# A change to a kernel

A Trainium2 kernel in raw Bass. Each change is traced through the code before it is run; then its result is given, and at the end why.

## The inputs

From the reference program:

~~~python
D_MODEL = 1024
BATCH = 1
SEQ = 256
DEPTH = 2
N_MIXERS = 4
PLE_DIM = 256
EPS = 1e-6
DSA_PATTERNS = ((128, 1), (512, 4), (2048, 16))
DSA_GROUPS = len(DSA_PATTERNS)
DSA_HEADS = 8
DSA_HEAD_DIM = D_MODEL // DSA_HEADS
DSA_IN = DSA_GROUPS * 3 * DSA_HEADS * DSA_HEAD_DIM
MLA_HEADS = D_MODEL // 64
MLA_Q_LORA = D_MODEL // 4
MLA_KV_LORA = D_MODEL // 8
MLA_NOPE = 64
MLA_ROPE = 32
MLA_V = 64
MLA_IN = MLA_Q_LORA + MLA_KV_LORA + MLA_ROPE
MLA_THETA = 10000.0
Q_BLOCK = 128
RET_HEADS = D_MODEL // 256
RET_QK = 256
RET_V = 512
RET_IN = RET_HEADS * (2 * RET_QK + 2 * RET_V)
RET_CHUNK = 128
RET_THETA = 10000.0
SSD_D_INNER = 2 * D_MODEL
SSD_HEAD_DIM = 64
SSD_HEADS = SSD_D_INNER // SSD_HEAD_DIM
SSD_GROUPS = 4
SSD_HEADS_PER_GROUP = SSD_HEADS // SSD_GROUPS
SSD_STATE = 128
SSD_CONV = 4
SSD_CONV_DIM = SSD_D_INNER + 2 * SSD_GROUPS * SSD_STATE
SSD_IN = SSD_D_INNER + SSD_CONV_DIM + SSD_HEADS
SSD_CHUNK = 128
MOE_GROUPS = 4
MOE_EXPERTS_PER_GROUP = 8
~~~

The reference program's inputs, by name, type and shape:

~~~text
x: float32 [1, 256, 1024]
p: float32 [2, 1, 256, 256]
norm_mix: float32 [2, 1024]
norm_moe: float32 [2, 1024]
norm_ple: float32 [2, 1024]
norm_final: float32 [1024]
dsa_w_in: float32 [1024, 9216]
dsa_w_out: float32 [1024, 1024]
mla_w_in: float32 [1024, 416]
mla_q_norm: float32 [256]
mla_w_qb: float32 [256, 1536]
mla_kv_norm: float32 [128]
mla_w_kvb: float32 [128, 2048]
mla_w_out: float32 [1024, 1024]
ret_w_in: float32 [1024, 6144]
ret_gn_w: float32 [2048]
ret_w_out: float32 [2048, 1024]
ssd_w_in: float32 [1024, 5152]
ssd_conv_w: float32 [4, 3072]
ssd_conv_b: float32 [3072]
ssd_dt_bias: float32 [32]
ssd_A_log: float32 [32]
ssd_D: float32 [32]
ssd_norm_w: float32 [2048]
ssd_w_out: float32 [2048, 1024]
moe_w_group: float32 [2, 1024, 4]
moe_b_group: float32 [2, 4]
moe_w_expert: float32 [2, 1024, 32]
moe_b_expert: float32 [2, 32]
moe_w_gate: float32 [2, 32, 1024, 512]
moe_w_up: float32 [2, 32, 1024, 512]
moe_w_down: float32 [2, 32, 512, 1024]
ple_w: float32 [2, 256, 1024]
ple_w_gate: float32 [2, 1024, 1024]
~~~

## The kernel

This version passes the check below. Parts that the changes do not touch are left out, as marked.

~~~python
from contextlib import ExitStack
import numpy as np
import concourse.bass as bass
from concourse import mybir
F32 = mybir.dt.float32
F32R = mybir.dt.float32r
I32 = mybir.dt.int32
U32 = mybir.dt.uint32
ALU = mybir.AluOpType
ACT = mybir.ActivationFunctionType
AX = mybir.AxisListType
P = 128
T = 256
TC = T // P
D = 1024
KD = D // P
EPS = 1e-6
BIG = 1.0e30
GROUPS, HEADS, DH = 3, 8, 128
PATTERNS = ((128, 1), (512, 4), (2048, 16))
DSA_SCALE = DH ** -0.5
MH, NOPE, ROPE, MV = 16, 64, 32, 64
QK = NOPE + ROPE
QL, KVL = 256, 128
MLA_IN = QL + KVL + ROPE
MLA_SCALE = QK ** -0.5
HALF = ROPE // 2
NG, EPG, NE, FF = 4, 8, 32, 512
NR = NG + NE
CW = 32
CAP = 32
GE = P // CW
NGRP = NE // GE
NSLOT = (NGRP + 1) * P
BODY = 8
ITERS = NE // BODY
PLE = 256
# ... lines 38 to 47 left out
class Tiles:
    DSA_OUT = 0
    MOE = [DSA_OUT + 2, 0]
    PLE = [MOE[0] + 3 * NE, 0]
    MLA = PLE[0] + 3
    MLA_OUT = MLA + 3
# ... lines 54 to 83 left out
C_ID, C_LOW, C_CAUSAL = 0, 128, 256
C_SLOPE = C_CAUSAL + 384
C_SLOT = C_SLOPE + GROUPS * HEADS
C_EID = C_SLOT + NGRP
# ... lines 88 to 121 left out
class Link:
    def __init__(self, eng, sem):
        self.eng, self.sem, self.n, self.base = eng, sem, 0, 0
    def __call__(self, ins):
        self.n += 1
        ins.then_inc(self.sem, 1)
        self.eng.wait_ge(self.sem, self.base + self.n)
    def enter(self, it, per):
        self.base, self.before, self.per = it * per, self.n, per
# ... lines 131 to 133 left out
def build(nc, x, out, consts, distances, gains, routers, rows, p_t, dsa_w_in, dsa_w_out, mla_w_in, mla_w_qb,
          mla_w_kvb, mla_w_out, moe_w_gate, moe_w_up, moe_w_down, ple_w, ple_w_gate):
    ctx = ExitStack()
    with ctx:
# ... lines 138 to 140 left out
        def S(name):
            if name not in sems:
                sems[name] = ctx.enter_context(nc.semaphore(name))
            return sems[name]
# ... lines 145 to 151 left out
        hs, hs_at = sb_at("hs", [P, TC, KD, P])
# ... lines 153 to 155 left out
        small = sb("small", [P, 256])
# ... lines 157 to 160 left out
        ps = ctx.enter_context(nc.psum_tensor("ps", [P, 8, 512], F32))
        ident = cst[:, C_ID:C_ID + P]
        def part(ap, at, *dims):
            n = 1
            for d in dims:
                n *= d
            v = ap[:, at:at + n]
            if len(dims) == 2:
                v = v.rearrange("p (a b) -> p a b", b=dims[1])
            elif len(dims) == 3:
                v = v.rearrange("p (a b c) -> p a b c", b=dims[1], c=dims[2])
            return v
        def scratch(at, *dims):
            return part(scr, at, *dims)
        def tile(t, k, n, at=0):
            return ring[:, Tiles.slot(t), :][:, at:at + k * n].rearrange("p (k n) -> p k n", n=n)
        landed = [S(f"landed_{s}") for s in range(RING)]
        landed_dsa = [S(f"landed_dsa_{s}") for s in range(2 * DTILES)]
        def wait_tile(eng, t, more=0):
            eng.wait_ge(landed[Tiles.slot(t)], 16 * (Tiles.fills(t) + more))
# ... lines 181 to 201 left out
        m_qT = scratch(0, MH, T)
        m_kT = scratch(4096, MH, T)
        m_q = scratch(8192, TC, MH * QK)
        m_pT = [scratch(8192, 2, 384), scratch(8960, 2, 384)]
        m_o = scratch(9728, KD, T)
        m_lat = scratch(11264, TC, MLA_IN)
        m_kr = scratch(12096, TC, QK)
        hs_flat = hs[:, :, :, :].rearrange("p c k t -> p (c k t)")
# ... lines 210 to 215 stand in the diff
        e_xT = [scratch(2304, KD, P), scratch(3328, KD, P)]
        e_wide = scratch(0, KD, 512)
        e_wide_d = scratch(0, FF // P, D)
# ... lines 219 to 237 left out
        r_b = scratch(12544 + KD * NR, 2 * NR)
        junk_d, junk_a = [scratch(1024 * c, 512) for c in range(TC)], [scratch(1024 * c + 512, 512) for c in range(TC)]
        f_gain = scratch(11272, D)
# ... lines 241 to 252 stand in the diff
        ev8 = part(small, 72, TC, 8)
        ngm = small[:, 88:90]
        gsum = small[:, 90:92]
        eg4 = small[:, 92:96]
        gif = small[:, 96:98]
        ef = part(small, 98, TC, 2)
        dif = small[:, 102:104]
        rr = part(small, 104, TC, 2)
        fits = part(small, 108, TC, 2)
        wgt = part(small, 112, TC, 2)
        wov = part(small, 116, TC, 2)
        slot_of = part(small, 120, TC, 2)
        cmax = small[:, 124:125]
# ... lines 266 to 272 stand in the diff
            v = ps[:, b, :]
            return v if not dims else part(v, 0, *dims)
        block = ctx.enter_context(nc.Block())
# ... lines 276 to 280 left out
        def _(sp):
# ... lines 282 to 285 left out
            def load(t, src, k, n):
                wait_free(t)
                sp.dma_start(tile(t, k, n), src).then_inc(landed[Tiles.slot(t)], 16)
# ... lines 289 to 334 left out
            def load_overflow(l):
                sp.wait_ge(S("flag_ready"), l + 1)
                count = sp.value_load(flag[0:1, l:l + 1], min_val=0, max_val=T)
                with sp.If(count > CAP):
                    sp.wait_ge(S("scattered"), (NGRP + 1) * (l + 1))
# ... lines 340 to 394 left out
        def _(act):
# ... lines 396 to 398 left out
            def square(i, c):
                wait_x(act, i, c, 1)
                act.activation(junk_a[c], x_sb[:, c, 512:D], ACT.Square, accum_out=ss[:, c, 1:2]).then_inc(S("sq_a"), 1)
            def scale(i, c):
                act.activation(hs[:, c, 4:8, :], x_sb[:, c, :].rearrange("p (t k) -> p k t", k=KD)[:, 4:8, :],
                               ACT.Copy, scale=rstd[:, c:c + 1]).then_inc(S("hs_a"), 1)
            def norm_together(i):
# ... lines 406 to 408 left out
                act.activation(root, root, ACT.Sqrt, scale=1.0 / D).then_inc(S("root_ready"), TC)
# ... lines 410 to 412 left out
            def norm_chunk(i, c):
                square(i, c)
                act.wait_ge(S("var_ready"), TC * i + c + 1)
                act.activation(root[:, c:c + 1], root[:, c:c + 1], ACT.Sqrt, scale=1.0 / D).then_inc(S("root_ready"), 1)
# ... lines 417 to 419 left out
            def high_qk(h, g, par, first=False):
# ... lines 421 to 424 left out
                act.copy(w_qk_hi[(GROUPS * par + g) % 2], w_qk[par][g]).then_inc(S("w_qk_high"), 1)
            def high_v(h, par, first=False):
# ... lines 427 to 429 left out
                act.copy(w_v_hi, w_v[par]).then_inc(S("w_v_high"), 1)
            def copy_qk(h, g, buf, first=False):
# ... lines 432 to 434 left out
                act.copy(a_qk[buf][:, g, :], bank(proj_bank(buf, g))).then_inc(S("qk_copied"), 1)
            def attend(h):
# ... lines 437 to 439 left out
                act.activation(s0, s0, ACT.Exp, bias=a_nmx[:, 0:1], scale=DSA_SCALE,
                               accum_out=a_den[:, 0:1]).then_inc(S("e_ready"), 1)
                act.activation(s1, s1, ACT.Exp, bias=a_nmx[:, 1:2], scale=DSA_SCALE,
                               accum_out=a_den[:, 1:2]).then_inc(S("e_ready"), 1)
            def copy_pT(h):
                for b in (0, 2):
                    act.wait_ge(S("pT_ready"), 3 * h + b + 1)
                    act.copy(a_pT[:, 3 * b:3 * b + 3, :], bank(5, 4, P)[:, 0:3, :]).then_inc(S("pT_copied_a"), 1)
# ... lines 448 to 468 left out
            for c in range(TC):
                act.wait_ge(S("hT_ready"), 2 * c + 2)
                act.copy(hT_hi[:, :, c * P:(c + 1) * P], hT[:, :, c * P:(c + 1) * P]).then_inc(S("hT_high"), 1)
# ... lines 472 to 489 left out
            def experts(l):
                for c in range(TC):
                    act.wait_ge(S("ngm_ready"), 2 * l + c + 1)
                    act.activation(eg4, r_lg[:, c, 0:NG], ACT.Exp, bias=ngm[:, c:c + 1],
                                   accum_out=gsum[:, c:c + 1]).then_inc(S("gsum_ready"), 1)
# ... lines 495 to 501 left out
                with act.Fori(0, ITERS) as it:
                    for i in range(BODY):
# ... lines 504 to 507 left out
                        if i % GE == 0:
                            grp = (NGRP + 1) * l + (BODY // GE) * it + i // GE
                            act.wait_ge(S("scattered"), grp + 1)
                        for q in (2, 3):
                            ins = act.copy(e_y[CW * (i % GE):CW * (i % GE) + CW, T * q:T * q + T],
                                           bank(6)[CW * q:CW * q + CW, 0:T])
                        ins.then_inc(S("y_copied_a"), 1)
# ... lines 515 to 523 left out
                act.wait_ge(S("scattered"), (NGRP + 1) * (l + 1))
                for c in range(TC):
                    act.copy(x_sb[:, c, 512:D], bank(2 * c + 1)).then_inc(S("y_taken_a"), 1)
            def ple(l):
                norm_together(3 * l + 2)
                table(ACT.Sigmoid)
                for c in range(TC):
# ... lines 531 to 534 left out
                    table(ACT.Sqrt)
                    norm_chunk(3 * l + 3, c)
            table(ACT.Sqrt)
            for c in range(TC):
                norm_chunk(1, c)
            experts(0)
# ... lines 541 to 553 stand in the diff
            for j in range(MH // 2):
                act.wait_ge(S("k_ready"), j + 1)
                act.copy(m_kT[0:NOPE, 2 * j:2 * j + 2, :], bank(3 + 4 * (j % 2), 2, T)[0:NOPE, :, :]).then_inc(S("k_copied"), 1)
            for j in range(MH // 2):
                if j % 2 == 1:
                    act.wait_ge(S("qT_ready"), j + 1)
                    act.copy(m_qT[0:QK, 2 * j:2 * j + 2, :], bank(6, 2, T)[0:QK, :, :]).then_inc(S("qT_copied_a"), 1)
            def m_exps(j):
                act.wait_ge(S("m_nmx"), j + 1)
# ... lines 563 to 579 stand in the diff
            experts(1)
            ple(1)
        @block.vector
        def _(dve):
            link = Link(dve, S("dve_link"))
            def square(i, c):
                wait_x(dve, i, c, 0)
                dve.tensor_tensor_reduce(out=junk_d[c], in0=x_sb[:, c, 0:512], in1=x_sb[:, c, 0:512], scale=1.0,
                                         scalar=0.0, op0=ALU.mult, op1=ALU.add,
                                         accum_out=ss[:, c, 0:1]).then_inc(S("sq_d"), 1)
            def roots(i, a, b):
                dve.wait_ge(S("sq_d"), TC * i + b)
                dve.wait_ge(S("sq_a"), TC * i + b)
                dve.scalar_tensor_tensor(out=root[:, a:b], in0=ss[:, a:b, 0], scalar=EPS * D, in1=ss[:, a:b, 1],
                                         op0=ALU.add, op1=ALU.add).then_inc(S("var_ready"), b - a)
                dve.wait_ge(S("root_ready"), TC * i + b)
                dve.reciprocal(rstd[:, a:b], root[:, a:b]).then_inc(S("rstd_ready"), b - a)
                dve.wait_ge(S("rstd_ready"), TC * i + b)
            def scale(i, c):
                dve.tensor_scalar(hs[:, c, 0:4, :], x_sb[:, c, :].rearrange("p (t k) -> p k t", k=KD)[:, 0:4, :],
                                  rstd[:, c:c + 1], None, ALU.mult).then_inc(S("hs_d"), 1)
            def gains_on(i, c):
# ... lines 602 to 604 left out
                for b in range(2):
                    dve.wait_ge(S("hT_turned"), 4 * i + 2 * c + b + 1)
                    dve.tensor_tensor(hT[:, 4 * b:4 * b + 4, c * P:(c + 1) * P], bank(4 + 2 * c + b, 4, P),
                                      gain[:, 4 * b:4 * b + 4].unsqueeze(2).to_broadcast([P, 4, P]),
                                      ALU.mult).then_inc(S("hT_ready"), 1)
# ... lines 610 to 631 left out
            def low_qk(h, g, par):
                dve.wait_ge(S("w_qk_high"), GROUPS * h + g + 1)
                dve.tensor_tensor(w_qk_lo[par][g], w_qk[par][g],
                                  w_qk_hi[(GROUPS * par + g) % 2].bitcast(F32), ALU.subtract).then_inc(S("w_qk_low"), 1)
            def low_v(h, par):
                dve.wait_ge(S("w_v_high"), h + 1)
                dve.tensor_tensor(w_v_lo[par], w_v[par], w_v_hi.bitcast(F32),
                                  ALU.subtract).then_inc(S("w_v_low"), 1)
            def copy_v(h, buf, first=False):
                for c in range(TC):
# ... lines 642 to 644 left out
                    dve.tensor_copy(a_v[buf][:, :, c * P:(c + 1) * P],
                                    bank(proj_bank(buf, GROUPS + c), 4, P)[:, 0:GROUPS, :]).then_inc(S("v_copied"), 1)
            def softmax_head(h):
                dve.wait_ge(S("s_ready"), h + 1)
                for g in range(GROUPS):
                    slope = cst[:, bass.ds(C_SLOPE + GROUPS * h + g, 1)]
                    src = bank(3)[:, 2 * P * g:2 * P * g + 2 * P] if g < 2 else bank(4)[:, 0:2 * P]
                    dve.scalar_tensor_tensor(out=a_s0[:, g, :], in0=a_dist[:, g, P:2 * P], scalar=slope,
                                             in1=bank(2)[:, P * g:P * g + P], op0=ALU.mult, op1=ALU.add)
                    ins = dve.scalar_tensor_tensor(out=a_s1[:, g, :], in0=a_dist[:, g, :], scalar=slope,
                                                   in1=src, op0=ALU.mult, op1=ALU.add)
                ins.then_inc(S("s_taken"), 1)
# ... lines 657 to 659 left out
                dve.tensor_scalar(a_nmx, a_mx, -DSA_SCALE, None, ALU.mult).then_inc(S("nmx_ready"), 1)
            def softmax_tail(h):
# ... lines 662 to 665 left out
                dve.tensor_scalar(s0, s0, a_den[:, 0:1], None, ALU.mult).then_inc(S("p_ready"), 1)
                dve.tensor_scalar(s1, s1, a_den[:, 1:2], None, ALU.mult).then_inc(S("p_ready"), 1)
# ... lines 668 to 681 left out
            for c in range(TC):
                dve.wait_ge(S("hT_high"), c + 1)
                dve.tensor_tensor(hT_lo[:, :, c * P:(c + 1) * P], hT[:, :, c * P:(c + 1) * P],
                                  hT_hi[:, :, c * P:(c + 1) * P].bitcast(F32), ALU.subtract).then_inc(S("hT_low"), 1)
# ... lines 686 to 704 left out
            def add_mixed(l):
                def add(c, n):
                    dve.wait_ge(S("mix_out"), 4 * l + 2 * c + n + 1)
                    x_half = x_sb[:, c, 512 * n:512 * n + 512]
                    dve.tensor_tensor(x_half, x_half, bank(2 * c + n), ALU.add).then_inc(S("x_added"), 1)
                return add
            def choose(l, c):
# ... lines 712 to 715 left out
                lg, bias = bank(4)[:, c * NR:(c + 1) * NR], r_b[:, l * NR:(l + 1) * NR]
# ... lines 717 to 719 left out
                dve.tensor_scalar(ngm[:, c:c + 1], gm8[:, c, 0:1], -1.0, None, ALU.mult).then_inc(S("ngm_ready"), 1)
# ... lines 721 to 729 left out
                for a, m in enumerate((r_m0, r_m1)):
                    ins = dve.tensor_scalar(m[:, c, :], cst[:, C_EID:C_EID + NE], ef[:, c, a:a + 1], None, ALU.is_equal)
                ins.then_inc(S("choice_ready"), 1)
# ... lines 733 to 736 left out
            def place(l, c):
                dve.wait_ge(S("choice_ready"), TC * l + c + 1)
                dve.wait_ge(S("ranks_ready"), TC * l + c + 1)
                for a, m in enumerate((r_m0, r_m1)):
                    ins = dve.tensor_tensor_reduce(out=r_junk[:, NE * a:NE * a + NE], in0=bank(5)[:, NE * c:NE * c + NE],
# ... lines 742 to 752 left out
            def weigh_choices(l):
                dve.wait_ge(S("dexp_ready"), l + 1)
                dve.wait_ge(S("gsum_ready"), 2 * l + 2)
                link(dve.scalar_tensor_tensor(out=den1, in0=dif, scalar=1.0, in1=gsum, op0=ALU.add, op1=ALU.mult))
                link(dve.reciprocal(w_in[:, :, 0], den1))
                link(dve.tensor_tensor(w_in[:, :, 1], w_in[:, :, 0], dif, ALU.mult))
                link(dve.tensor_tensor(wgt, w_in, fits, ALU.mult))
                dve.tensor_tensor(wov, w_in, wgt, ALU.subtract)
                link(dve.tensor_reduce(cmax[0:1, :], bank(5)[0:1, 2 * NE:3 * NE], AX.X, ALU.max))
                dve.tensor_copy(flag[0:1, l:l + 1], cmax[0:1, :]).then_inc(S("flag_ready"), 1)
                dve.wait_ge(S("flag_ready"), l + 1)
            def later_slots(l):
                for c in range(TC):
                    one_hot(c, P, NSLOT).then_inc(S("oneh_ready"), 1)
                for c in range(TC):
# ... lines 768 to 777 stand in the diff
                norm_staged(3 * l + 1, add_mixed(l), lambda: choose(l, 0), lambda: place(l, 0))
                choose(l, 1)
                dve.tensor_tensor(dif, ev8[:, :, 1], ev8[:, :, 0], ALU.subtract).then_inc(S("dif_ready"), 1)
# ... lines 781 to 787 stand in the diff
                    link.enter(it, 2 * BODY // GE)
                    for i in range(BODY):
                        e = NE * l + BODY * it + i
                        grp = (BODY // GE) * it + i // GE
                        dve.wait_ge(S("silu_ready"), e + 1)
                        dve.wait_ge(S("up_ready"), e + 1)
                        dve.tensor_tensor(e_h, e_sil, bank(5)[:, 0:P], ALU.mult).then_inc(S("h_ready"), 1)
# ... lines 795 to 797 left out
                        if i % GE == 0:
                            dve.wait_ge(S("scattered"), (NGRP + 1) * l + grp + 1)
                        for q in (0, 1):
                            ins = dve.tensor_copy(e_y[CW * (i % GE):CW * (i % GE) + CW, T * q:T * q + T],
                                                  bank(6)[CW * q:CW * q + CW, 0:T])
                        ins.then_inc(S("y_copied_d"), 1)
                        if i % GE in (1, 2):
                            take_gathered(l, grp + 1, i % GE - 1, (i // GE + 1) % 2)
                        if i % GE == 2:
# ... lines 807 to 811 left out
                            dve.tensor_tensor(e_sc, e_sc, e_sc2, ALU.add).then_inc(S("sc_ready"), 1)
                link.leave(ITERS)
                count = dve.value_load(flag[0:1, l:l + 1], min_val=0, max_val=T)
                with dve.If(count > CAP):
                    with dve.Fori(0, NE) as e:
                        for c in range(TC):
                            dve.wait_ge(S(f"o_silu{l}"), TC * e + c + 1)
                            dve.wait_ge(S(f"o_up{l}"), TC * e + c + 1)
                            dve.scalar_tensor_tensor(out=o_sil[:, c, :], in0=o_sil[:, c, :],
                                                     scalar=r_wo[:, c, bass.ds(e, 1)], in1=bank(6 + c),
                                                     op0=ALU.mult, op1=ALU.mult).then_inc(S(f"o_h{l}"), 1)
# ... lines 823 to 825 left out
                dve.wait_ge(S("scattered"), (NGRP + 1) * (l + 1))
                for c in range(TC):
                    dve.tensor_copy(x_sb[:, c, 0:512], bank(2 * c)).then_inc(S("y_taken_d"), 1)
            def add_ple(l):
                def add(c, n):
# ... lines 831 to 833 left out
                    link(dve.tensor_tensor(g, g, bank(2 * c + n), ALU.mult))
                    x_half = x_sb[:, c, 512 * n:512 * n + 512]
                    dve.tensor_tensor(x_half, x_half, g, ALU.add).then_inc(S("x_added"), 1)
                return add
# ... lines 838 to 871 stand in the diff
            for c in range(TC):
                if c == 1:
                    dve.wait_ge(S("q_copied_a"), 1)
                qh = m_q[:, c, :].rearrange("p (h n) -> p h n", n=QK)
                q1, q2 = qh[:, :, NOPE:NOPE + HALF], qh[:, :, NOPE + HALF:QK]
# ... lines 877 to 889 stand in the diff
                dve.tensor_copy(m_v[:, c, :], ps[:, b:b + 2, :].rearrange("p a b -> p (a b)")).then_inc(S("mv_copied"), 1)
            for j in range(0, MH // 2, 2):
                dve.wait_ge(S("qT_ready"), j + 1)
                dve.tensor_copy(m_qT[0:QK, 2 * j:2 * j + 2, :], bank(2, 2, T)[0:QK, :, :]).then_inc(S("qT_copied_d"), 1)
            causal = cst[:, C_CAUSAL:C_CAUSAL + 384].unsqueeze(1).to_broadcast([P, 2, 384])
            def m_scores(j):
# ... lines 896 to 910 stand in the diff
                    for c, (a, b) in enumerate(((0, P), (P, 3 * P))):
# ... lines 912 to 919 stand in the diff
            for c in range(TC):
                for n in range(2):
                    add(c, n)
# ... lines 923 to 927 left out
                dve.scalar_tensor_tensor(out=x_sb[:, c, :], in0=x_sb[:, c, :], scalar=rstd[:, c:c + 1], in1=f_gain,
                                         op0=ALU.mult, op1=ALU.mult).then_inc(S("final_ready"), 1)
        @block.tensor
        def _(pe):
# ... lines 932 to 943 left out
            def project_qk(h, g, buf, first=False):
# ... lines 945 to 950 left out
                for which in range(2):
                    cols = slice(which * DH, (which + 1) * DH)
# ... lines 953 to 976 left out
            def turn(h, first=False):
                pe.wait_ge(S("p_ready"), 2 * h + 2)
                for b in range(3):
# ... lines 980 to 983 left out
                    for g in range(GROUPS):
                        src = a_s0[:, g, :] if b == 0 else a_s1[:, g, (b - 1) * P:b * P]
# ... lines 986 to 1019 left out
            def mix_part(l, o, c, n, ks, last=True):
                t = (Tiles.DSA_OUT, Tiles.MLA_OUT)[l] + n
                for k in ks:
                    mm = pe.matmul(bank(2 * c + n), o[:, k, c * P:(c + 1) * P], tile(t, KD, 512)[:, k, :],
                                   start=(k == 0), stop=(k == KD - 1))
                if last:
                    mm.then_inc(S("mix_out"), 1)
# ... lines 1027 to 1030 left out
            pe.wait_ge(S("o_copied"), HEADS - 1)
            mix_part(0, a_o, 0, 0, range(KD - 1), last=False)
            turn(HEADS - 1)
# ... lines 1034 to 1043 stand in the diff
                i, o = 3 * l + 1, (a_o, m_o)[l]
                low = cst[:, C_LOW:C_LOW + P]
                all_ones = ones.to_broadcast([P, P])
# ... lines 1047 to 1061 left out
                def seed(c):
                    pe.wait_ge(S("x_added"), 8 * l + 2 * c + 2)
                    for n in range(2):
                        mm = pe.matmul(bank(2 * c + n), ident, x_sb[:, c, 512 * n:512 * n + 512], start=True, stop=True)
                    return mm
                for n in range(2):
                    mix_part(l, o, 0, n, [KD - 1])
                mix_part(l, o, 1, 0, range(KD))
                turn_rows(i, 0)
                mix_part(l, o, 1, 1, range(KD // 2), last=False)
                logits(0)
# ... lines 1073 to 1084 stand in the diff
                        col = (slot_of, wgt)[a // 2][:, c, a % 2:a % 2 + 1]
# ... lines 1086 to 1093 stand in the diff
                with pe.Fori(0, ITERS) as it:
                    for i in range(BODY):
                        e = NE * l + BODY * it + i
                        grp = (BODY // GE) * it + i // GE
                        t = base + 3 * i
                        more = (3 * BODY // RING) * it
                        xT = e_xT[(i // GE) % 2][:, :, CW * (i % GE):CW * (i % GE) + CW]
                        if i % GE == 0:
                            pe.wait_ge(S("xT_ready"), xt0 + 2 * grp + 2)
# ... lines 1103 to 1111 left out
                        pe.transpose(bank(5)[:, P:2 * P], e_h, ident).then_inc(S("hT_e"), 1)
# ... lines 1113 to 1120 left out
                        if i % GE in (1, 2):
                            pe.wait_ge(S("oneh_ready"), TC * (l + 1))
                            pe.wait_ge(S("xT_ready"), xt0 + 2 * grp + 2 + (i % GE - 1))
# ... lines 1124 to 1126 left out
                        if i % GE == GE - 1:
                            pe.wait_ge(S("sc_ready"), NGRP * l + grp + 1)
# ... lines 1129 to 1133 left out
                            mm.then_inc(S("scattered"), 1)
# ... lines 1135 to 1157 left out
            def ple(l):
# ... lines 1159 to 1170 left out
                for c in range(TC):
                    pe.wait_ge(S("hT_ready"), 4 * (3 * l + 2) + 2 * c + 2)
                    for n in range(2):
# ... lines 1174 to 1178 left out
                                           start=(k == 0), stop=(k == KD - 1))
                        mm.then_inc(S("pg_ready"), 1)
                        if l == 0 and c == 1 and n == 0:
# ... lines 1182 to 1187 stand in the diff
                    turn_rows(3, 1)
                pe.wait_ge(S("hT_ready"), 12 + 2 * c + 2)
                for k in range(KD):
# ... lines 1191 to 1215 stand in the diff
                if j >= 2:
                    pe.wait_ge(S("k_copied"), j - 1)
                for h2 in range(2):
                    mm = pe.matmul(bank(3 + 4 * (j % 2), 2, T)[0:NOPE, h2, :], kvb[:, 2 * j + h2, 0:NOPE], m_kvT,
                                   start=True, stop=True)
                mm.then_inc(S("k_ready"), 1)
            for c in range(TC):
                b = 4 if c == 0 else 0
                pe.wait_ge(S("q_copied_d" if c == 0 else "q_copied_a"), 1)
                for n in range(2):
# ... lines 1226 to 1232 stand in the diff
                for h2 in range(2):
                    for c in range(TC):
                        mm = pe.transpose(bank(6 if j % 2 else 2, 2, T)[0:QK, h2, c * P:(c + 1) * P],
                                          m_q[:, c, QK * (2 * j + h2):QK * (2 * j + h2) + QK], ident)
                mm.then_inc(S("qT_ready"), 1)
            pe.wait_ge(S("qT_copied_a"), MH // 4)
            pe.wait_ge(S("qT_copied_d"), MH // 4)
            pe.wait_ge(S("k_copied"), MH // 2)
            pe.wait_ge(S("mv_copied"), TC)
            def m_scores(j):
                for h2 in range(2):
                    q, k = m_qT[0:QK, 2 * j + h2, :], m_kT[0:QK, 2 * j + h2, :]
                    b = (5 if j % 2 else 0) + h2
# ... lines 1246 to 1260 stand in the diff
                    pe.wait_ge(S("m_pT_copied_d"), j)
                for h2 in range(2):
# ... lines 1263 to 1270 stand in the diff
                    pe.wait_ge(S("m_o_copied"), j)
                for h2 in range(2):
                    dst = bank(4)[MV * h2:MV * h2 + MV, :]
                    v = [m_v[:, c, MV * (2 * j + h2):MV * (2 * j + h2) + MV] for c in range(TC)]
                    pT = m_pT[j % 2][:, h2, :]
                    pe.matmul(dst[:, 0:P], v[0], pT[:, 0:P], start=True, stop=True)
# ... lines 1277 to 1282 stand in the diff
def kernel(**inputs):
    import concourse.bacc as bacc
    from concourse.bass_utils import run_bass_kernel_spmd
# ... lines 1286 to 1310 left out
~~~

## The check

Each version is built for the chip and then run in the instruction-level simulator with its race detector on. The run must end, and the outputs must be finite and agree with the reference within bounds. A version can fail by a data race, a semaphore race, a deadlock, NaN or inf, wrong values, a read of memory that it has not written, or a refusal by the build. The simulator fills memory that was never written with NaN and refuses most reads of bytes that still belong to an earlier tile. The race detector takes semaphore waits and drains, with what follows from them, as order. Queue order serves between TensorE's matmuls and transposes, except in the row-tile case below; on another engine it does not order a compute instruction's write after an earlier compute instruction's read, whatever the distance. It also counts as data races, when nothing orders them, two engines on one PSUM bank and 32-partition quadrant, reads included; two matmuls from different row tiles of one tiling mode into one bank and quadrant; and two Pool instructions in which different Q7 cores both read or both write the same 16 partitions, the cores being counted from each operand's start partition. A wait on an engine's compute instruction covers its earlier compute instructions. Most reads of SBUF or PSUM bytes last written under another tensor's name are refused, padding included.

## Change 1, to the kernel above

~~~diff
--- before.py
+++ after.py
@@ -210,6 +210,7 @@
         m_qlT = part(hs_flat, 0, QL // P, T)
         m_kvT = hs_flat[:, 512:512 + T]
         m_s = [part(hs_flat, 0, 2, 384), part(hs_flat, 768, 2, 384)]
+        m_rope_k = scratch(12288, 8, HALF)
         m_rope = [scratch(11264 + T * j, MH, HALF) for j in range(4)]
         m_v = hT[:, :, :].rearrange("p k t -> p (k t)").rearrange("p (c n) -> p c n", c=TC)
         e_oneh = scratch(0, TC, NSLOT)
@@ -241,12 +242,12 @@
         ss = part(small, 0, TC, 2)
         rstd = small[:, 134:136]
         root = small[:, 138:140]
-        spare = iter(range(204, 256))
+        spare = iter(range(140, 256))
         a_mx, a_nmx, a_den = small[:, 4:6], small[:, 6:8], small[:, 8:10]
-        m_ss = part(small, 12, 2, TC)
-        m_rs = part(small, 16, 2, TC)
+        m_ss = part(small, 12, TC, 2)
+        m_rs = part(small, 16, TC, 2)
         m_mx = part(small, 20, 2, 2)
-        m_nmx = part(small, 24, 2, 2)
+        m_nmx = [part(small, 24, 2, 2), part(small, 92, 2, 2)]
         m_den = [part(small, 28, 2, 2), part(small, 32, 2, 2)]
         gp8 = part(small, 40, TC, 8)
         gm8 = part(small, 56, TC, 8)
@@ -266,7 +267,7 @@
         w_in = part(small, 128, TC, 2)
         den1 = small[:, 132:134]
         ones = small[:, 136:137]
-        m_t = [part(small, 140, TC, HALF), part(small, 172, TC, HALF)]
+        m_t = [[m_rope_k[:, 4 * c + n, :] for n in range(4)] for c in range(TC)]
         gi8 = part(small_u, 0, TC, 8)
         ei8 = part(small_u, 16, TC, 8)
         def bank(b, *dims):
@@ -541,13 +542,14 @@
             ple(0)
             for c in range(TC):
                 act.wait_ge(S("lat_ready"), c + 1)
-                act.copy(m_lat[:, c, :], bank(c)[:, 0:MLA_IN]).then_inc(S("lat_copied"), 1)
-                act.wait_ge(S("lat_copied"), c + 1)
                 for j, (a, b) in enumerate(((0, QL), (QL, QL + KVL))):
-                    act.activation(junk_a[c][:, a:b], m_lat[:, c, a:b], ACT.Square,
-                                   accum_out=m_ss[:, j, c:c + 1]).then_inc(S("lat_sq"), 1)
-            act.wait_ge(S("lat_var"), 2)
-            act.activation(m_rs, m_ss, ACT.Sqrt).then_inc(S("lat_root"), 1)
+                    ins = act.activation(junk_a[c][:, a:b], bank(c)[:, a:b], ACT.Square, accum_out=m_ss[:, c, j:j + 1])
+                ins.then_inc(S("lat_sq"), 1)
+                act.wait_ge(S("lat_var"), c + 1)
+                act.activation(m_rs[:, c, :], m_ss[:, c, :], ACT.Sqrt).then_inc(S("lat_root"), 1)
+            act.wait_ge(S("lnT"), 2)
+            act.copy(m_kT[NOPE:QK, :, :], bank(3)[NOPE:QK, T:2 * T].unsqueeze(1).to_broadcast([ROPE, MH, T])
+                     ).then_inc(S("kr_spread"), 1)
             table(ACT.Exp)
             act.wait_ge(S("q_ready"), 2)
             act.copy(m_q[:, 1, :], ps[:, 0:3, :].rearrange("p a b -> p (a b)")).then_inc(S("q_copied_a"), 1)
@@ -563,17 +565,22 @@
                 for h2 in range(2):
                     for c, (a, b) in enumerate(((0, P), (P, 3 * P))):
                         ins = act.activation(m_s[j % 2][:, h2, a:b], m_s[j % 2][:, h2, a:b], ACT.Exp,
-                                             bias=m_nmx[:, c, h2:h2 + 1], scale=MLA_SCALE,
+                                             bias=m_nmx[j % 2][:, c, h2:h2 + 1], scale=MLA_SCALE,
                                              accum_out=m_den[j % 2][:, c, h2:h2 + 1])
                 ins.then_inc(S("m_exp"), 1)
-            m_exps(0)
+            def m_copy_o(j):
+                act.wait_ge(S("m_o_ready"), j + 1)
+                act.copy(m_o[:, j, :], bank(4)[:, 0:T]).then_inc(S("m_o_copied"), 1)
+            for j in range(2):
+                m_exps(j)
             for j in range(MH // 2):
-                if j + 1 < MH // 2:
-                    m_exps(j + 1)
                 act.wait_ge(S("m_pT_ready"), j + 1)
                 act.copy(m_pT[j % 2][:, 1, :], bank(3)[:, 0:384]).then_inc(S("m_pT_copied_a"), 1)
-                act.wait_ge(S("m_o_ready"), j + 1)
-                act.copy(m_o[:, j, :], bank(4)[:, 0:T]).then_inc(S("m_o_copied"), 1)
+                if j >= 1:
+                    m_copy_o(j - 1)
+                if j + 2 < MH // 2:
+                    m_exps(j + 2)
+            m_copy_o(MH // 2 - 1)
             table(ACT.Sqrt)
             for c in range(TC):
                 norm_chunk(4, c)
@@ -768,10 +775,10 @@
                     link(dve.tensor_scalar(r_wo[:, c, :], r_m0[:, c, :], wov[:, c, 0:1], None, ALU.mult))
                     link(dve.scalar_tensor_tensor(out=r_wo[:, c, :], in0=r_m1[:, c, :], scalar=wov[:, c, 1:2],
                                                   in1=r_wo[:, c, :], op0=ALU.mult, op1=ALU.add))
-            def take_gathered(l, grp, half, buf):
+            def take_gathered(l, grp, half, buf, src=bank(7, 4, P)):
                 gain = part(wts, W_GAIN + (3 * l + 1) * KD, KD)
                 dve.wait_ge(S("gathered"), (2 * (NGRP + 1)) * l + 2 * grp + half + 1)
-                dve.tensor_tensor(e_xT[buf][:, 4 * half:4 * half + 4, :], bank(7, 4, P),
+                dve.tensor_tensor(e_xT[buf][:, 4 * half:4 * half + 4, :], src,
                                   gain[:, 4 * half:4 * half + 4].unsqueeze(2).to_broadcast([P, 4, P]),
                                   ALU.mult).then_inc(S("xT_ready"), 1)
             def experts(l):
@@ -781,7 +788,7 @@
                 place(l, 1)
                 weigh_choices(l)
                 for half in range(2):
-                    take_gathered(l, 0, half, 0)
+                    take_gathered(l, 0, half, 0, bank(4 if half else 7, 4, P))
                 later_slots(l)
                 dve.wait_ge(S("rows_copied"), l + 1)
                 with dve.Fori(0, ITERS) as it:
@@ -838,34 +845,38 @@
             experts(0)
             norm_together(2)
             norm_staged(3, add_ple(0), lambda: None)
-            dve.wait_ge(S("lat_sq"), 4)
-            link(dve.tensor_scalar(m_ss[:, 0, :], m_ss[:, 0, :], 1.0 / QL, EPS, ALU.mult, ALU.add))
-            dve.tensor_scalar(m_ss[:, 1, :], m_ss[:, 1, :], 1.0 / KVL, EPS, ALU.mult, ALU.add).then_inc(S("lat_var"), 2)
-            dve.wait_ge(S("lat_root"), 1)
-            link(dve.reciprocal(m_rs, m_rs))
-            for c in range(TC):
-                for j, (a, b) in enumerate(((0, QL), (QL, QL + KVL))):
-                    dve.tensor_scalar(m_lat[:, c, a:b], m_lat[:, c, a:b], m_rs[:, j, c:c + 1], None,
-                                      ALU.mult).then_inc(S("ln_ready"), 1)
             cos = part(cst, C_COS, TC, HALF)
             sin = part(cst, C_SIN, TC, HALF)
-            link(dve.memset(m_kr[:, :, 0:NOPE], 0.0))
-            k1, k2 = m_lat[:, :, QL + KVL:QL + KVL + HALF], m_lat[:, :, QL + KVL + HALF:MLA_IN]
-            for o, (u, v, op) in enumerate((((k1, cos), (k2, sin), ALU.subtract), ((k1, sin), (k2, cos), ALU.add))):
-                link(dve.tensor_tensor(m_t[0], u[0], u[1], ALU.mult))
-                link(dve.tensor_tensor(m_t[1], v[0], v[1], ALU.mult))
-                ins = dve.tensor_tensor(m_kr[:, :, NOPE + HALF * o:NOPE + HALF * o + HALF], m_t[0], m_t[1], op)
-                if o == 0:
-                    link(ins)
-            ins.then_inc(S("kr_ready"), 1)
-            dve.wait_ge(S("lnT"), 1)
             qg, kvg = part(wts, W_QG, QL // P), wts[:, W_KVG:W_KVG + 1]
-            dve.tensor_tensor(m_qlT, bank(2, 2, T), qg.unsqueeze(2).to_broadcast([P, 2, T]),
-                              ALU.mult).then_inc(S("lnT_copied"), 1)
-            dve.tensor_scalar(m_kvT, bank(3)[:, 0:T], kvg, None, ALU.mult).then_inc(S("lnT_copied"), 1)
-            dve.tensor_copy(m_kT[NOPE:QK, :, :],
-                            bank(3)[NOPE:QK, T:2 * T].unsqueeze(1).to_broadcast([ROPE, MH, T])
-                            ).then_inc(S("lnT_copied"), 1)
+            def lat_norm(c):
+                dve.wait_ge(S("lat_sq"), c + 1)
+                link(dve.tensor_scalar(m_ss[:, c, 0:1], m_ss[:, c, 0:1], 1.0 / QL, EPS, ALU.mult, ALU.add))
+                dve.tensor_scalar(m_ss[:, c, 1:2], m_ss[:, c, 1:2], 1.0 / KVL, EPS, ALU.mult,
+                                  ALU.add).then_inc(S("lat_var"), 1)
+                dve.wait_ge(S("lat_root"), c + 1)
+                link(dve.reciprocal(m_rs[:, c, :], m_rs[:, c, :]))
+                for j, (a, b) in enumerate(((0, QL), (QL, QL + KVL))):
+                    dve.tensor_scalar(m_lat[:, c, a:b], bank(c)[:, a:b], m_rs[:, c, j:j + 1], None,
+                                      ALU.mult).then_inc(S("ln_ready"), 1)
+                k1, k2 = bank(c)[:, QL + KVL:QL + KVL + HALF], bank(c)[:, QL + KVL + HALF:MLA_IN]
+                t, kr = m_t[c], m_kr[:, c, :]
+                cc, sn = cos[:, c, :], sin[:, c, :]
+                dve.memset(kr[:, 0:NOPE], 0.0)
+                dve.tensor_tensor(t[0], k1, cc, ALU.mult)
+                dve.tensor_tensor(t[1], k2, sn, ALU.mult)
+                dve.tensor_tensor(t[2], k1, sn, ALU.mult)
+                link(dve.tensor_tensor(t[3], k2, cc, ALU.mult))
+                dve.tensor_tensor(kr[:, NOPE:NOPE + HALF], t[0], t[1], ALU.subtract)
+                dve.tensor_tensor(kr[:, NOPE + HALF:QK], t[2], t[3], ALU.add).then_inc(S("kr_ready"), 1)
+            def lat_gains(c):
+                dve.wait_ge(S("lnT"), c + 1)
+                cols = slice(c * P, (c + 1) * P)
+                dve.tensor_tensor(m_qlT[:, :, cols], bank(2, 2, T)[:, :, cols],
+                                  qg.unsqueeze(2).to_broadcast([P, 2, P]), ALU.mult).then_inc(S("lnT_copied"), 1)
+                dve.tensor_scalar(m_kvT[:, cols], bank(3)[:, cols], kvg, None, ALU.mult).then_inc(S("lnT_copied"), 1)
+            for c in range(TC):
+                lat_norm(c)
+                lat_gains(c)
             dve.wait_ge(S("q_ready"), 1)
             dve.tensor_copy(m_q[:, 0, :], ps[:, 4:7, :].rearrange("p a b -> p (a b)")).then_inc(S("q_copied_d"), 1)
             dve.wait_ge(S("q_copied_d"), 1)
@@ -877,13 +888,13 @@
                 cb = cos[:, c, :].unsqueeze(1).to_broadcast([P, MH, HALF])
                 sn = sin[:, c, :].unsqueeze(1).to_broadcast([P, MH, HALF])
                 t = m_rope
-                link(dve.tensor_tensor(t[0], q1, cb, ALU.mult))
-                link(dve.tensor_tensor(t[1], q2, sn, ALU.mult))
-                link(dve.tensor_tensor(t[2], q1, sn, ALU.mult))
+                dve.tensor_tensor(t[0], q1, cb, ALU.mult)
+                dve.tensor_tensor(t[1], q2, sn, ALU.mult)
+                dve.tensor_tensor(t[2], q1, sn, ALU.mult)
                 link(dve.tensor_tensor(t[3], q2, cb, ALU.mult))
-                dve.tensor_tensor(q1, t[0], t[1], ALU.subtract).then_inc(S("q_rot"), 1)
+                dve.tensor_tensor(q1, t[0], t[1], ALU.subtract)
                 dve.tensor_tensor(q2, t[2], t[3], ALU.add).then_inc(S("q_rot"), 1)
-                dve.wait_ge(S("q_rot"), 2 * (c + 1))
+                dve.wait_ge(S("q_rot"), c + 1)
             for c in range(TC):
                 dve.wait_ge(S("mv_ready"), c + 1)
                 b = 4 if c == 0 else 0
@@ -896,15 +907,10 @@
                 dve.wait_ge(S("m_s_ready"), j + 1)
                 src = ps[:, 0:2, 0:384] if j % 2 == 0 else ps[:, 5:7, 0:384]
                 link(dve.tensor_tensor(m_s[j % 2], src, causal, ALU.add))
-                link(dve.tensor_reduce(m_mx[:, 0, :], m_s[j % 2][:, :, 0:P], AX.X, ALU.max))
+                dve.tensor_reduce(m_mx[:, 0, :], m_s[j % 2][:, :, 0:P], AX.X, ALU.max)
                 link(dve.tensor_reduce(m_mx[:, 1, :], m_s[j % 2][:, :, P:3 * P], AX.X, ALU.max))
-                if j >= 1:
-                    dve.wait_ge(S("m_exp"), j)
-                dve.tensor_scalar(m_nmx, m_mx, -MLA_SCALE, None, ALU.mult).then_inc(S("m_nmx"), 1)
-            m_scores(0)
-            for j in range(MH // 2):
-                if j + 1 < MH // 2:
-                    m_scores(j + 1)
+                dve.tensor_scalar(m_nmx[j % 2], m_mx, -MLA_SCALE, None, ALU.mult).then_inc(S("m_nmx"), 1)
+            def m_probs(j):
                 dve.wait_ge(S("m_exp"), j + 1)
                 link(dve.reciprocal(m_den[j % 2], m_den[j % 2]))
                 for h2 in range(2):
@@ -912,8 +918,17 @@
                         ins = dve.tensor_scalar(m_s[j % 2][:, h2, a:b], m_s[j % 2][:, h2, a:b],
                                                 m_den[j % 2][:, c, h2:h2 + 1], None, ALU.mult)
                 ins.then_inc(S("m_p"), 1)
+            for j in range(2):
+                m_scores(j)
+                if j == 1:
+                    m_probs(0)
+            for j in range(MH // 2):
+                if j + 1 < MH // 2:
+                    m_probs(j + 1)
                 dve.wait_ge(S("m_pT_ready"), j + 1)
                 dve.tensor_copy(m_pT[j % 2][:, 0, :], bank(2)[:, 0:384]).then_inc(S("m_pT_copied_d"), 1)
+                if j + 2 < MH // 2:
+                    m_scores(j + 2)
             experts(1)
             norm_together(5)
             add = add_ple(1)
@@ -1034,10 +1049,10 @@
             mix_part(0, a_o, 0, 1, range(KD - 1), last=False)
             weigh(HEADS - 1, 1)
             pe.wait_ge(S("o_copied"), HEADS)
-            def gather(l, grp, half):
+            def gather(l, grp, half, to=bank(7, 4, P)):
                 for k in range(4):
                     for c in range(TC):
-                        mm = pe.matmul(bank(7)[:, k * P:(k + 1) * P], hs[:, c, 4 * half + k, :],
+                        mm = pe.matmul(to[:, k, :], hs[:, c, 4 * half + k, :],
                                        e_oneh[:, c, bass.ds(P * grp, P)], start=(c == 0), stop=(c == TC - 1))
                 mm.then_inc(S("gathered"), 1)
             def experts(l):
@@ -1073,12 +1088,13 @@
                 mix_part(l, o, 1, 1, range(KD // 2, KD))
                 ranks(0)
                 seed(0)
+                seed(1).then_inc(S("scattered"), 1)
                 turn_rows(i, 1)
                 logits(1)
-                seed(1).then_inc(S("scattered"), 1)
                 ranks(1)
                 pe.wait_ge(S("oneh_first"), TC * (l + 1))
                 gather(l, 0, 0)
+                gather(l, 0, 1, bank(4, 4, P))
                 pe.wait_ge(S("flag_ready"), l + 1)
                 for a in range(4):
                     for c in range(TC):
@@ -1086,8 +1102,6 @@
                         mm = pe.matmul(bank(5 + a // 2)[:, (a % 2) * T + c * P:(a % 2) * T + (c + 1) * P],
                                        col.to_broadcast([P, P]), ident, start=True, stop=True)
                 mm.then_inc(S("rows_ready"), 1)
-                pe.wait_ge(S("xT_ready"), 2 * (NGRP + 1) * l + 1)
-                gather(l, 0, 1)
                 pe.wait_ge(S("rows_copied"), l + 1)
                 base = Tiles.MOE[l]
                 xt0 = 2 * (NGRP + 1) * l
@@ -1182,6 +1196,23 @@
                             turn_rows(3, 0)
             experts(0)
             ple(0)
+            def turn_latents(c):
+                cols = slice(c * P, (c + 1) * P)
+                pe.wait_ge(S("ln_ready"), 2 * c + 2)
+                for k in range(QL // P):
+                    pe.transpose(bank(2, 2, T)[:, k, cols], m_lat[:, c, k * P:(k + 1) * P], ident)
+                pe.transpose(bank(3)[:, cols], m_lat[:, c, QL:QL + KVL], ident)
+                pe.wait_ge(S("kr_ready"), c + 1)
+                pe.transpose(bank(3)[0:QK, T + c * P:T + (c + 1) * P], m_kr[:, c, :], ident).then_inc(S("lnT"), 1)
+            def project_q(c):
+                pe.wait_ge(S("lnT_copied"), 2 * c + 2)
+                b = 4 if c == 0 else 0
+                for n in range(3):
+                    for k in range(QL // P):
+                        mm = pe.matmul(bank(b + n), m_qlT[:, k, c * P:(c + 1) * P],
+                                       tile(Tiles.MLA + 1, QL // P, MH * QK)[:, k, 512 * n:512 * n + 512],
+                                       start=(k == 0), stop=(k == QL // P - 1))
+                mm.then_inc(S("q_ready"), 1)
             wait_tile(pe, Tiles.MLA)
             for c in range(TC):
                 if c == 1:
@@ -1191,25 +1222,12 @@
                     mm = pe.matmul(bank(c)[:, 0:MLA_IN], hT[:, k, c * P:(c + 1) * P],
                                    tile(Tiles.MLA, KD, MLA_IN)[:, k, :], start=(k == 0), stop=(k == KD - 1))
                 mm.then_inc(S("lat_ready"), 1)
-            pe.wait_ge(S("ln_ready"), 4)
-            for c in range(TC):
-                for k in range(QL // P):
-                    pe.transpose(bank(2, 2, T)[:, k, c * P:(c + 1) * P], m_lat[:, c, k * P:(k + 1) * P], ident)
-                pe.transpose(bank(3)[:, c * P:(c + 1) * P], m_lat[:, c, QL:QL + KVL], ident)
-            pe.wait_ge(S("kr_ready"), 1)
-            for c in range(TC):
-                mm = pe.transpose(bank(3)[0:QK, T + c * P:T + (c + 1) * P], m_kr[:, c, :], ident)
-            mm.then_inc(S("lnT"), 1)
-            pe.wait_ge(S("lnT_copied"), 3)
+            turn_latents(0)
             wait_tile(pe, Tiles.MLA + 1)
-            for c in range(TC):
-                b = 4 if c == 0 else 0
-                for n in range(3):
-                    for k in range(QL // P):
-                        mm = pe.matmul(bank(b + n), m_qlT[:, k, c * P:(c + 1) * P],
-                                       tile(Tiles.MLA + 1, QL // P, MH * QK)[:, k, 512 * n:512 * n + 512],
-                                       start=(k == 0), stop=(k == QL // P - 1))
-                mm.then_inc(S("q_ready"), 1)
+            project_q(0)
+            turn_latents(1)
+            project_q(1)
+            pe.wait_ge(S("kr_spread"), 1)
             wait_tile(pe, Tiles.MLA + 2)
             kvb = tile(Tiles.MLA + 2, MH, NOPE + MV)
             for j in range(MH // 2):
@@ -1226,7 +1244,7 @@
                     mm = pe.matmul(bank(b + n), m_kvT[:, c * P:(c + 1) * P],
                                    kvb[:, 8 * n:8 * n + 8, NOPE:NOPE + MV], start=True, stop=True)
                 mm.then_inc(S("mv_ready"), 1)
-            pe.wait_ge(S("q_rot"), 4)
+            pe.wait_ge(S("q_rot"), TC)
             for j in range(MH // 2):
                 if j >= 2:
                     pe.wait_ge(S("qT_copied_a" if j % 2 else "qT_copied_d"), j // 2)
@@ -1246,15 +1264,7 @@
                     pe.matmul(bank(b)[:, 0:P], q[:, 0:P], k[:, 0:P], start=True, stop=True)
                     mm = pe.matmul(bank(b)[:, P:3 * P], q[:, P:T], k, start=True, stop=True)
                 mm.then_inc(S("m_s_ready"), 1)
-            m_scores(0)
-            for j in range(MH // 2):
-                if j + 1 < MH // 2:
-                    m_scores(j + 1)
-                else:
-                    for n in range(2):
-                        wait_tile(pe, Tiles.MLA_OUT + n)
-                    pe.wait_ge(S("m_o_copied"), j)
-                    mix_part(1, m_o, 0, 0, range(KD - 1), last=False)
+            def m_turn(j):
                 pe.wait_ge(S("m_p"), j + 1)
                 if j >= 1:
                     pe.wait_ge(S("m_pT_copied_a"), j)
@@ -1263,8 +1273,7 @@
                     for b in range(3):
                         mm = pe.transpose(bank(2 + h2)[:, b * P:(b + 1) * P], m_s[j % 2][:, h2, b * P:(b + 1) * P], ident)
                 mm.then_inc(S("m_pT_ready"), 1)
-                if j == MH // 2 - 1:
-                    mix_part(1, m_o, 0, 1, range(KD - 1), last=False)
+            def m_weigh(j):
                 pe.wait_ge(S("m_pT_copied_a"), j + 1)
                 pe.wait_ge(S("m_pT_copied_d"), j + 1)
                 if j >= 1:
@@ -1277,6 +1286,23 @@
                     pe.matmul(dst[:, P:T], v[0], pT[:, P:2 * P], start=True, stop=False)
                     mm = pe.matmul(dst[:, P:T], v[1], pT[:, 2 * P:3 * P], start=False, stop=True)
                 mm.then_inc(S("m_o_ready"), 1)
+            for j in range(2):
+                m_scores(j)
+            for j in range(MH // 2 - 1):
+                m_turn(j)
+                if j + 2 < MH // 2:
+                    pe.wait_ge(S("m_nmx"), j + 1)
+                    m_scores(j + 2)
+                if j >= 1:
+                    m_weigh(j - 1)
+            m_turn(MH // 2 - 1)
+            m_weigh(MH // 2 - 2)
+            m_weigh(MH // 2 - 1)
+            for n in range(2):
+                wait_tile(pe, Tiles.MLA_OUT + n)
+            pe.wait_ge(S("m_o_copied"), MH // 2 - 1)
+            for n in range(2):
+                mix_part(1, m_o, 0, n, range(KD - 1), last=False)
             pe.wait_ge(S("m_o_copied"), MH // 2)
             experts(1)
             ple(1)
~~~

### Trace

1. Hunks in order.
 - Views: new `m_rope_k` at scratch 12288 (128 floats); `spare` from 140; `m_ss`/`m_rs` indexed [c][j]; second `m_nmx` at small 92..96; `m_t` moves to `m_rope_k`.
 - ACT latents: squares straight from `bank(c)`, per-chunk `lat_sq`/`lat_var`/`lat_root`; a new copy of `bank(3)` into `m_kT` with `kr_spread`. ACT attention loop: `m_copy_o` later, exps two ahead.
 - DVE: `take_gathered` gets `src`; half 1 reads bank 4. `lat_norm`/`lat_gains` per chunk; `q_rot` one per chunk; `m_scores`/`m_probs` reordered.
 - PE: `gather` gets `to`; `seed(1)` earlier; `turn_latents`/`project_q` per chunk; `kr_spread` wait; MLA loop deeper.

2. Space. `m_lat` spans 11264..12096, `m_kr` 12096..12288, `m_rope_k` 12288..12416. `m_rope` spans 11264..12288, so it clears `m_rope_k`. `f_gain` spans 11272..12296, touching 8 floats of `m_rope_k`. It also covers `m_kr`, whose PE transposes follow the last `m_rope_k` read by `kr_ready`; its load is left out. Who else uses 12288..12416 is in left-out lines too.

3. `m_nmx[1]` shares small 92..96 with `eg4`. Is that a race? ACT writes `eg4` in `experts(0)`; DVE waits `gsum_ready` 2 in `weigh_choices` before any `m_nmx` write. ACT's next `eg4` write waits `ngm_ready`, which DVE raises after its `m_exp` waits. Ordered both ways.

4. Group 0 gather. `gather(l, 0, 1, bank(4, 4, P))` follows `pe.wait_ge(S("oneh_first"), TC * (l + 1))`. Bank 4 held the logits, read by DVE in `choose`, which precedes `place`, whose `choice_ready` waits imply it. The line raising `oneh_first` is left out, but its name and count of TC per layer point to `place`, behind those waits. Counts: `gathered` 1 and 2, matched by halves 0 and 1. The loop's first trip waits `xT_ready` at `xt0 + 2`, so both banks 7 and 4 are read before reuse. Closed.

5. `seed(1).then_inc(S("scattered"), 1)` now precedes `turn_rows(i, 1)`. It waits `x_added` 8l+4, all four mixed adds, each with its own wait on `mix_out` issued earlier on PE. Banks 2 and 3 are read by those adds, so the wait covers them. `place(l, 0)` needs `ranks(0)`, which is still earlier on PE. No cycle appears in the printed lines.

6. Squares and norms, c=0. ACT waits `lat_ready` 1, reads `bank(0)`, raises `lat_sq` to 1. DVE waits `lat_sq` 1 before touching bank 0. ACT waits `lat_var` 1, takes the root, raises `lat_root` 1. c=1: ACT reads bank 1 while DVE still reads bank 0; DVE takes bank 1 only after `lat_sq` 2. The two squares write disjoint `junk_a` columns and accumulators, and the single increment is on the later one, which covers the earlier. Each DVE `tensor_tensor` takes one PSUM input (`k1` or `k2`) and one SBUF input, legal under the Trainium skill's PSUM page. `t[0..2]` are unlinked, but `link` on `t[3]` waits for all four.

7. `turn_latents(0)` writes columns 0:128 of each half of bank 2, `bank(3)[:, 0:128]` and `bank(3)[0:96, 256:384]`, then `lnT` becomes 1. DVE `lat_gains(0)` reads bank 2, then bank 3, raising `lnT_copied` to 2. `project_q(0)` waits for 2, so `turn_latents(1)` writes banks 2 and 3 only after those reads. `lnT` becomes 2 on its last transpose.

8. Who reads bank 3 once `lnT` is 2? On ACT:
 `act.wait_ge(S("lnT"), 2)`
 `act.copy(m_kT[NOPE:QK, :, :], bank(3)[NOPE:QK, T:2 * T]...)`
 That reads bank 3, partitions 64..95, the third quadrant. On DVE, `lat_gains(1)`:
 `dve.wait_ge(S("lnT"), c + 1)`, which is 2,
 then the bank 2 multiply, then `dve.tensor_scalar(m_kvT[:, cols], bank(3)[:, cols], kvg, ...)`, on partitions 0..127 of bank 3, the third quadrant included.
 Does anything order the two? The DVE instruction waits only on `lnT`; `kr_spread` is waited by PE alone. ACT waits nothing that follows the DVE read: before the copy its last waits are `lat_var` 2 and `lnT` 2, both earlier than `lat_gains(1)`. PE's `lnT_copied` 4 wait leads to `q_ready` 2, which ACT waits for only after the copy. So no chain exists in either direction.

9. Do disjoint columns or two reads save it? Columns 128:256 and 256:512 differ, but the Trainium skill's PSUM page says ScalarE-read with VectorE-read of one bank and quadrant collides, at disjoint columns too, and the check counts reads. They are also likely to overlap in time: the ACT copy is 16×256 = 4096 elements per partition, far longer than the bank 2 multiply of 256 that precedes DVE's bank 3 read. In the old code one DVE queue did both reads, so this pair of engines is new. This stays open as a fault.

10. After it. `project_q(1)` writes banks 0..2 after `lnT_copied` 4, past DVE's reads. `k_ready` j=0 writes bank 3 after `kr_spread` 1 and `lnT_copied` 4. `m_rope` writes overlap `m_lat`, but DVE has waited `lnT` 2, past PE's last read. `q_rot` counts 2, matching `pe.wait_ge(S("q_rot"), TC)`.

11. MLA loop. j=0: PE scores 0 and 1, turn 0 on `m_p` 1, waits `m_nmx` 1, scores 2 into banks 0,1, already read. DVE: scores 0, 1, probs 0, probs 1, copy, then scores 2 into `m_s[0]` after `m_pT_ready` 1. Middle, j=3: PE turn 3, scores 5 after `m_nmx` 4, weigh 2. ACT copies probabilities 3, output 2, then exps 5 on `m_nmx` 6. `m_pT[1]` at j=3 is rewritten after `m_pT_ready` 4, and PE issued weigh 1 before turn 3. End: turn 7, weigh 6, weigh 7, then mixes on `m_o_copied` 7. No cycle and no overwrite.

12. Forecast. The only fault found is the unordered ACT and DVE pair on bank 3, partitions 64..95, in the chunk-1 latent step. It is missing order on every schedule, and nothing earlier in the printed lines fails. The expected report is a data race as a PSUM bank conflict.

Verdict before the run: it fails with a data race (chance of passing: 6 in 100).

### Result

The version failed with a data race.

~~~text
PsumBankConflict: PSUM bank conflict (core 0): Activation READ(ps) and the earlier DVE READ(ps) both use PSUM bank 3, partitions 64-95, and nothing orders them: the earlier instruction is DVE instruction #478 and engine Activation is only synchronized with DVE instructions through #476.
Prior Instruction I-2171 : DVE TensorScalarPtr out=[dt.float32@hs_set+640:[[2048, 128], [1, 128]]] in=[dt.float32@ps_set+1664:[[4096, 128], [1, 128]], dt.float32@wts_set+50:[[51, 128], [1, 1]]] op0=AluOpType.mult reverse0=False op1=AluOpType.bypass reverse1=False apply_transpose=False is_tensor_scalar_addr=False is_scalar_tensor_tensor=False is_tensor_tensor_scan=False negate_second_output=False  update:S[lnT_copied]++1
Current Instruction I-1137 : ACT TensorCopy wait:S[lnT]>=2 out=[dt.float32@scr_set+839680:[[13056, 32], [1, 4096]]] in=[dt.float32@ps_set+263936:[[4096, 32], [0, 16], [1, 256]]]  update:S[kr_spread]++1
~~~

## Trying a fix

Step 8 found this fault, and step 9 why disjoint columns and two reads do not excuse it: I-2171, DVE #478, is the chunk-1 `m_kvT` read, and I-1137 is the ACT copy behind `lnT` 2, while ACT knows DVE only through #476. The copy must wait for `lnT_copied` 4 instead.

~~~diff
--- before.py
+++ after.py
@@ -548,5 +548,5 @@
                 act.wait_ge(S("lat_var"), c + 1)
                 act.activation(m_rs[:, c, :], m_ss[:, c, :], ACT.Sqrt).then_inc(S("lat_root"), 1)
-            act.wait_ge(S("lnT"), 2)
+            act.wait_ge(S("lnT_copied"), 2 * TC)
             act.copy(m_kT[NOPE:QK, :, :], bank(3)[NOPE:QK, T:2 * T].unsqueeze(1).to_broadcast([ROPE, MH, T])
                      ).then_inc(S("kr_spread"), 1)
~~~

Each `lat_gains` raises `lnT_copied` twice, so 4 is the chunk-1 bank 3 read itself. DVE waited `lnT` 2 before it, so the last transposes stay ordered before the ACT copy. No cycle arises: that read needs `lat_root` 2, which ACT raises before the new wait, and the first wait on `kr_spread` comes later on PE. The remaining risk is a second fault in the deeper attention loop or the left-out lines, hidden until now. Chance of passing: 82 in 100.

The patched version passed the check.

The run confirms that the fault is gone and that no second one was hidden in this check; no chip ran the patched version. The patch cures the fault: the ACT copy now follows DVE's chunk-1 bank 3 read. It gives up only the overlap of that copy with the two chunk-1 gain instructions, keeps the rest of the change, and no other printed place needs mending. The word "must" before the patch is too strict: a DVE wait for `kr_spread` 1 before its chunk-1 bank 3 read would order the pair the other way round (not run). No run tested the other hunks alone.

## Why change 1 failed

The check states the deciding rule: two engines on one PSUM bank and quadrant need an order, reads included. Before the change DVE made both reads from its own queue, so no second engine was there to order.

A chip would be harmed when the reads overlap: the Trainium skill's PSUM page reports ScalarE-read against VectorE-read raising `PSUM_COLLISION`, with wrong data mostly returned (this kernel on a chip: not run).

The trace in hindsight. Step 8 decided it, and step 9 closed the disjoint-columns escape with the PSUM page; its sizes hold, 16·256 = 4096 and 2·128 = 256.

Step 6 is false in "Each DVE `tensor_tensor` takes one PSUM input": of the six in `lat_norm`, four read `bank(c)`; the two that write `kr` read only `t`. Its legality finding stands.

Step 2 left other users of 12288..12416 open, and step 4 took `oneh_first` from its name; both rested on left-out lines. The patched version's pass, with one wait altered, settles those doubts for the simulator, and bears out steps 10 and 11 there.

To carry over. When one of several reads of a PSUM bank moves to another engine, check that each pair of reads that the two engines make in one quadrant of that bank is ordered, in either direction; a semaphore from the producer orders each reader after the write, not the readers with each other.
